# A change to a kernel

A Trainium2 kernel in Tile. Each change is traced through the code before it is run; then its result is given, and at the end why.

## The inputs

From the reference program:

~~~python
D_MODEL = 1024
BATCH = 1
SEQ = 256
DEPTH = 2
DN_HEADS = 4
DN_DK = 128
DN_DV = 128
DN_CONV = 4
DN_CHUNK = 64
DN_WIDTH = DN_HEADS * DN_DV
POOL_WINDOWS = (2, 4, 8, 16)
POOL_GROUP = 128
POOL_WIDTH = POOL_GROUP * len(POOL_WINDOWS)
SA_HEADS = 4
SA_HEAD_DIM = 128
SA_WIDTH = SA_HEADS * SA_HEAD_DIM
IDX_HEADS = 4
IDX_DIM = 64
TOPK_MAX = 256
Q_BLOCK = 128
ROPE_THETA = 10000.0
NORM_EPS = 1e-6
N_BRANCH = 3
BRANCH_WIDTH = 512
SPLIT_SIZES = (DN_WIDTH, DN_WIDTH, DN_WIDTH, DN_WIDTH, DN_HEADS, DN_HEADS,
               POOL_WIDTH, POOL_WIDTH,
               SA_WIDTH, SA_WIDTH, SA_WIDTH, SA_WIDTH, IDX_HEADS * IDX_DIM, IDX_DIM, IDX_HEADS,
               N_BRANCH * D_MODEL)
IN_WIDTH = sum(SPLIT_SIZES)
HEAD_DIM = 64
H_SB = 4
H_FOX = 4
H_MLA = 4
H_DIL = 4
N_HEADS_OUT = H_SB + H_FOX + H_MLA + H_DIL
D_MIX = N_HEADS_OUT * HEAD_DIM
MLA_Q_LORA = 256
MLA_KV_LORA = 128
MLA_NOPE = 64
MLA_ROPE = 32
MLA_V = HEAD_DIM
N_BR = len(DIL_BRANCHES)
N_GROUPS = 4
def setup_inputs(seed=0):
    out = dict(first_inputs(seed))
    for name, value in second_inputs(seed + 1).items():
        if name != "x":
            out[name + "_2"] = value
    return out
def setup_inputs(seed=0):
    import zlib
    import numpy as np
    out = dict(_drawn_inputs(seed))
    spreads = {}
    factors = {'gate_b': 7.077,
     'dn_onorm': 4.514,
     'q_norm': 8.0,
     'k_norm': 8.0,
     'b_forget_2': 8.0,
     'g_cq_2': 8.0,
     'g_ckv_2': 8.0,
     'g_head_2': 5.798,
     'b_group_2': 8.0,
     'b_expert_2': 6.697}
    for name, (base, spread) in spreads.items():
        noise = np.random.default_rng([zlib.crc32(name.encode()), seed]).standard_normal(out[name].shape)
        drawn = base * np.exp(spread * noise) if base else spread * noise
        out[name] = jnp.asarray(drawn.astype(out[name].dtype))
    for name, factor in factors.items():
        out[name] = (out[name] * factor).astype(out[name].dtype)
    return out
~~~

## The kernel

This version passes the check below. Parts that the changes do not touch are left out, as marked.

~~~python
import math
from contextlib import ExitStack, contextmanager
import numpy as np
import concourse.bass as bass
import concourse.tile as tile
from concourse import mybir
F32 = mybir.dt.float32
F32R = mybir.dt.float32r
BF16 = mybir.dt.bfloat16
I32 = mybir.dt.int32
AF = mybir.ActivationFunctionType
OP = mybir.AluOpType
AX = mybir.AxisListType
PSUM = bass.MemoryType.PSUM
T = 256
D = 1024
DEPTH = 2
NEG = -1.0e30
MARK = -3.0e38
SLOTS = 64
NE = 16
ALPHA = (2.0 * DEPTH) ** 0.25
THETA = 10000.0
TOPK = 64
MAGIC = 1597463007.0
RING = 5
OUT_ORDER = (0, 1, 4, 5, 2, 3, 6, 7)
ONE = dict(w4=14, w4s=2, w2=4, w2n=16, w2s=1, w1=14, w1s=3, hi=3, lo=3, pd=4, p=2, pn=2)
TWO = dict(w4=11, w4b=5, w2=4, w2a=5, w2b=5, w1=2, w1a=6, w1b=4, w1o=16, hi=3, lo=3, pd=2, p=1, pa=2, pb=3)
MOE = dict(w4=11, w2=6, w1=6, w=19, p=8)
def _rope(half):
    j = np.arange(half, dtype=np.float32)
    inv = (np.float32(THETA) ** (-(j / np.float32(half)))).astype(np.float32)
    ang = np.arange(T, dtype=np.float32)[:, None] * inv[None, :]
    c, s = np.cos(ang), np.sin(ang)
    lay = lambda a: a.reshape(2, 128, 2 * half).transpose(1, 0, 2).reshape(128, 4 * half)
    return lay(np.concatenate([c, c], 1)), lay(np.concatenate([-s, s], 1))
def _consts():
# ... lines 39 to 59 left out
    for s in (1, 2, 4, 8, 16, 32, 64):
        b["mt%d" % s] = ((i[:, None] // (2 * s) == i[None, :] // (2 * s)) & (i[:, None] // s % 2 == 0)
                         & (i[None, :] // s % 2 == 1)) * 1.0
    b["identb"] = np.eye(128)
    b["causal"] = np.where(i[None, :] <= i[:, None], 0.0, NEG)
    b["causal01"] = (i[None, :] <= i[:, None]) * 1.0
    b["sb_t"] = np.where(i[:, None] < i[None, :], 0.0, NEG)
# ... lines 67 to 76 left out
        cnt = np.minimum(t + 1, w).astype(np.float32)
# ... lines 78 to 81 left out
    for src, off, lst, dt in ((f, fo, fl, np.float32), (b, bo, bl, ml_dtypes.bfloat16)):
# ... lines 83 to 91 left out
_FO, _FC, _BO, _BC, _BANDA, _BANDB = _consts()
_PV = {}
_W1 = {}
_W2 = {}
def _lay_t(w):
    k, n = w.shape
    return list(w.reshape(k // 128, 128, n // 128, 128).transpose(2, 1, 0, 3).reshape(n // 128, 128, k))
def _lay_n(w, kk):
    k, n = w.shape
    c = w.reshape(k // 128, 128, n).transpose(1, 0, 2)
    return [c[:, i:i + kk].reshape(128, -1) for i in range(0, k // 128, kk)]
def _pieces(groups, index):
    out = []
    for name, ps in groups:
        index[name] = (len(out), [p.shape[1] for p in ps])
        for p in ps:
            if p.shape[1] < 1024:
                p = np.concatenate([p, np.zeros((128, 1024 - p.shape[1]), p.dtype)], 1)
            out.append(p)
    return np.stack(out)
def _first_pieces(start, n):
    widths = {i0 + j: w for i0, ws in _W1.values() for j, w in enumerate(ws)}
    return [(i, widths[i]) for i in range(start, start + n)]
def arrays(inputs):
    cols = []
    def add(name, a):
        a = np.asarray(a).reshape(-1, 128)
        _PV[name] = (sum(c.shape[0] for c in cols), a.shape[0])
        cols.append(a)
# ... lines 121 to 125 left out
    pv = np.ascontiguousarray(np.concatenate(cols, 0).T)
# ... lines 127 to 130 left out
    rv = np.ascontiguousarray(np.concatenate(rows))[None, :]
    wr = np.concatenate([inputs["w_group_2"], inputs["w_expert_2"]], axis=2)
    wr = np.ascontiguousarray(wr.reshape(DEPTH, 8, 128, 20).transpose(0, 2, 1, 3))
# ... lines 134 to 166 left out
class K:
    def __init__(self, tc, ctx, I, out, stop=None):
        self.tc, self.nc, self.I, self.out, self.stop = tc, tc.nc, I, out, stop
        nc = tc.nc
        pool = lambda name, bufs, **k: ctx.enter_context(tc.tile_pool(name=name, bufs=bufs, **k))
        self.cp = pool("const", 1)
        self.xp = pool("xp", 1)
        self.sm = pool("small", 2)
        self.ring = pool("ring", RING)
        ld = nc.sync.dma_start
        const = lambda name, n, dt=F32: self.cp.tile([128, n], dt, name=name)
        self.x = self.xp.tile([128, 2, D], F32, name="x")
        xin = I["x"][0].rearrange("(b p) d -> p b d", p=128)
        nf, nb, npv, nr = _FC.shape[1], _BC.shape[1], I["pv"].shape[1], I["rv"].shape[1]
        fc, bc, pv, rv = const("fc", nf), const("bc", nb, BF16), const("pv", npv), const("rv", nr)
        self.wr = self.cp.tile([128, DEPTH, 8, 20], F32, name="wr")
        self.early, self.loads, self.bufs = [], 0, ONE
        early = lambda n: self.early.extend(
            self.load(I["p1"][0, i, :, :w], w) for i, w in _first_pieces(len(self.early), n))
        for tb in range(2):
# ... lines 187 to 192 left out
        ld(rv, bass.AP(tensor=I["rv"].tensor, offset=I["rv"].offset, ap=[[0, 128], [1, nr]]))
# ... lines 194 to 198 left out
        self.pv = {k: pv[:, o:o + n] for k, (o, n) in _PV.items()}
        self.rv = []
# ... lines 201 to 206 left out
    def phase(self, name, bufs):
        with self.tc.tile_pool(name=name, bufs=1, reuse_waits="tile") as self.wp, \
                self.tc.tile_pool(name=name + "p", bufs=1, space=PSUM, reuse_waits="tile") as self.pp:
            self.bufs, self.sub, self.loads = bufs, "", 0
            yield
    def _t(self, tag, n, name, shape, dt):
        tag = tag + self.sub if tag + self.sub in self.bufs else tag
        t = self.wp.tile([128, n], dt, name=name, tag=tag, bufs=self.bufs[tag])
        if len(shape) < 2:
            return t
        t = t[:, :math.prod(shape)]
        letters = "abcd"[:len(shape)]
        return t.rearrange("p (%s) -> p %s" % (" ".join(letters), " ".join(letters)),
                           **dict(zip(letters[:-1], shape[:-1])))
    def w4(self, name, *shape, dt=F32):
        return self._t("w4", 1024, name, shape, dt)
    def w2(self, name, *shape, dt=F32):
        return self._t("w2", 512, name, shape, dt)
    def w1(self, name, *shape, dt=F32):
        return self._t("w1", 256, name, shape, dt)
    def big(self, name, n, dt=F32):
        ts = [self.w4(name, 4, T, dt=dt) for _ in range((n + 3) // 4)]
        return [ts[i // 4][:, i % 4] for i in range(n)]
    def s(self, name, *shape, bufs=2, dt=F32):
        return self.sm.tile([128] + list(shape), dt, name=name, bufs=bufs)
    def junk(self, n):
        return self.sm.tile([128, 256], BF16, name="junk", tag="junk" + self.sub, bufs=2)[:, :n]
    def bank(self, tag=None):
        if tag is None:
            tag = "p" + self.sub if "p" + self.sub in self.bufs else "p"
        return self.pp.tile([128, 512], F32, name=tag, tag=tag, bufs=self.bufs[tag])
    def dbank(self):
        return self.bank("pd")
    def bank4(self):
        return self.bank().rearrange("p (h n) -> p h n", h=4)
    def mm(self, out, lhsT, rhs, start, stop):
        self.nc.tensor.matmul(out, lhsT, rhs, start=start, stop=stop, skip_group_check=True)
    def mm3(self, out, lhsT, rhs, start, stop):
        self.mm(out, lhsT[0], rhs[0], start, False)
        self.mm(out, lhsT[0], rhs[1], False, False)
        self.mm(out, lhsT[1], rhs[0], False, stop)
    def tr(self, out, in_):
        n = in_.shape[0]
        self.nc.tensor.transpose(out, in_, self.c["ident"][:n, :n])
    def load(self, src, n=1024):
        more = self.bufs.get("w", 0)
        if self.loads % (RING + more) < RING:
            t = self.ring.tile([128, 1024], F32, name="w", tag="w")
        else:
            t = self.wp.tile([128, 1024], F32, name="w", tag="w", bufs=more)
        self.loads += 1
        self.nc.sync.dma_start(t[:, :n], src)
        return t[:, :n]
    def split(self, a, hi, lo):
        self.nc.scalar.copy(hi, a)
        self.nc.vector.tensor_tensor(lo, a, hi.bitcast(F32), op=OP.subtract)
    def piece(self, src, n):
        w = self.early.pop(0) if self.early else self.load(src, n)
        hi = self.wp.tile([128, 1024], F32R, name="hi", tag="hi", bufs=self.bufs["hi"])[:, :n]
        lo = self.wp.tile([128, 1024], F32R, name="lo", tag="lo", bufs=self.bufs["hi"])[:, :n]
        self.split(w, hi, lo)
        return hi, lo
    def group(self, blk, l, name):
        i0, ns = (_W1 if blk == 1 else _W2)[name]
        for j, n in enumerate(ns):
            yield self.piece(self.I["p%d" % blk][l, i0 + j, :, :n], n)
    def proj_t(self, blk, l, name, act, use, per=1):
        kk = len(act[0])
        i, ps = 0, None
        for hi, lo in self.group(blk, l, name):
            v = [a.rearrange("p (k n) -> p k n", k=kk) for a in (hi, lo)]
            for j in range(per):
# ... lines 279 to 287 left out
                i += 1
    def proj_n(self, blk, l, name, act, n, use, extra=None):
        kk = len(act[0])
        k, g, ps = 0, 0, None
# ... lines 292 to 309 left out
    def rsqrt(self, dst, a):
        V = self.nc.vector
        sh = list(a.shape)
        t = self.sm.tile(sh, F32, name="rsq_t", tag="rsq_t" + self.sub)
        h = self.sm.tile(sh, F32, name="rsq_h", tag="rsq_h" + self.sub)
        V.tensor_scalar(dst.bitcast(I32), a.bitcast(I32), -0.5, MAGIC, op0=OP.mult, op1=OP.add)
        V.tensor_scalar(h, a, -0.5, None, op0=OP.mult)
        for _ in range(3):
            V.tensor_tensor(t, dst, dst, op=OP.mult)
            V.tensor_tensor(t, t, h, op=OP.mult)
            V.scalar_tensor_tensor(dst, t, 1.5, dst, op0=OP.add, op1=OP.mult)
    def rstd(self, dst, a, scale, eps):
        self.nc.vector.tensor_scalar(a, a, scale, eps, op0=OP.mult, op1=OP.add)
        self.rsqrt(dst, a)
    def softplus(self, dst, src, shape):
        nc = self.nc
        t = self.s("sp", *shape)
        nc.scalar.activation(t, src, AF.Abs)
        nc.scalar.activation(t, t, AF.Exp, scale=-1.0)
        nc.scalar.activation(t, t, AF.Ln, bias=1.0)
        nc.vector.scalar_tensor_tensor(dst, src, 0.0, t, op0=OP.max, op1=OP.add)
    def affine(self, i, dst, ps, scale, bias):
        nc = self.nc
        if i % 2:
# ... lines 334 to 345 left out
    def transposed(self, src, name, scale=None, bias=None, keep=True, table=None):
        full = self.big(name, 8) if keep else None
        hi, lo = self.big(name + "h", 8, F32R), self.big(name + "l", 8, F32R)
        for c in range(8):
            ps = self.bank()[:, :T]
            for tb in range(2):
                self.tr(ps[:, tb * 128:(tb + 1) * 128], src[tb][:, c * 128:(c + 1) * 128])
            col = lambda a: None if a is None else a[:, c:c + 1]
            f = full[c] if keep else self.w1("trf")
            r = self.affine(c, f, ps, col(scale), col(bias))
            if c == 0 and table:
                p = self.nc.scalar.preload_act_table_set(table)
                self.tc.add_manual_dep(p.ins, r.ins.name, mybir.DependencyInfo(
                    mybir.DependencyClass.NoSync, mybir.DependencyReason.DATA), reason="table")
            self.split(f, hi[c], lo[c])
        return full, (hi, lo)
    def rope(self, dst, src, cos, sin, half):
        V = self.nc.vector
        n = src.shape[1]
        bc = lambda a: a[:, None, :].to_broadcast([128, n, a.shape[1]])
        t = self.w2("ropet")[:, :n * 2 * half].rearrange("p (n d) -> p n d", n=n)
        V.tensor_tensor(t[:, :, :half], src[:, :, half:], bc(sin[:, :half]), op=OP.mult)
        V.tensor_tensor(t[:, :, half:], src[:, :, :half], bc(sin[:, half:]), op=OP.mult)
        V.tensor_tensor(dst, src, bc(cos), op=OP.mult)
        return t
    def softmax(self, ps, scale, dst):
        V = self.nc.vector
# ... lines 373 to 393 left out
    def layer1(self, l):
        nc, I, c, b = self.nc, self.I, self.c, self.b
        V, A = nc.vector, nc.scalar
        x = self.x
        pv = {k[:-1]: v for k, v in self.pv.items() if k.endswith(str(l)) and not k[:-1].endswith("_2")}
        rv = self.rv[l]
        bank, bank4, w1, w2, w4, s = self.bank, self.bank4, self.w1, self.w2, self.w4, self.s
        tok = lambda i: slice(i * 128, (i + 1) * 128)
# ... lines 402 to 414 left out
        for tb in range(2):
            A.activation(h[tb], x[:, tb], AF.Square, accum_out=ss[:, tb:tb + 1])
        self.rstd(r, ss, 1.0 / D, 1e-6)
        for tb in range(2):
            V.tensor_scalar(h[tb], x[:, tb], r[:, tb:tb + 1], None, op0=OP.mult)
        _, hT = self.transposed(h, "hT", pv["norm_g"], keep=False)
# ... lines 421 to 441 left out
        def conv(g, i, ps):
            y = z[g][:, i]
            tap = lambda j: cw[:, j * 12 + g * 4 + i:j * 12 + g * 4 + i + 1]
            A.activation(y, ps, AF.Copy, scale=tap(3))
            for j in (2, 1, 0):
                d = 3 - j
                V.scalar_tensor_tensor(y[:, d:], ps[:, :T - d], tap(j), y[:, d:], op0=OP.mult, op1=OP.add)
        def silu2(dst, src, t):
            A.activation(t, src, AF.Tanh, scale=0.5)
            V.scalar_tensor_tensor(dst, t, 1.0, src, op0=OP.add, op1=OP.mult)
# ... lines 452 to 456 left out
        zT = lambda g, h, ch: z[g][:, h, tok(ch)]
        beta, ga, gg, ea, ng = s("beta", 2, 4), s("ga", 2, 4), s("gg", 2, 4), s("ea", 4), s("ng", 2, 4)
        A.activation(beta, ba[:, :, 0:4], AF.Tanh, scale=0.5)
        V.tensor_scalar(beta, beta, 0.5, 0.5, op0=OP.mult, op1=OP.add)
# ... lines 461 to 464 left out
        V.tensor_tensor(ng, gg, bc4(ea), op=OP.mult)
        V.tensor_scalar(gg, ng, -1.0, None, op0=OP.mult)
        self.sub = "n"
        ps = bank()
# ... lines 469 to 477 left out
        self.sub = "n"
        kt = [t4("kt0"), t4("kt1")]
        sq, sk, rq, rk = s("sq", 2, 4), s("sk", 2, 4), s("rq", 2, 4), s("rk", 2, 4)
        for g, dst in ((1, sk), (0, sq)):
# ... lines 482 to 494 left out
        V.tensor_tensor(br, beta, rk, op=OP.mult)
        V.tensor_tensor(tl, tl, rk[:, 0], op=OP.mult)
        V.scalar_tensor_tensor(nkb, eg[:, 1], -1.0, br[:, 1], op0=OP.mult, op1=OP.mult)
        V.tensor_scalar(sv, beta, 0.5, None, op0=OP.mult)
        V.tensor_scalar(rq, rq, 128.0 ** -0.5, None, op0=OP.mult)
        m4 = lambda m: (c if m in c else b)[m][:, None, :].to_broadcast([128, 4, 128])
        LT, AT, TT, TN = [], [], [], []
        for ch in range(2):
# ... lines 503 to 515 left out
            L = t4("L")
# ... lines 517 to 528 left out
            V.tensor_tensor(tn, tn, m4("ident"), op=OP.add)
            V.scalar_tensor_tensor(tt, lt, -1.0, m4("mt1"), op0=OP.mult, op1=OP.mult)
            V.tensor_tensor(tt, tt, m4("ident"), op=OP.add)
# ... lines 532 to 535 left out
        for st in (2, 4, 8, 16, 32, 64):
# ... lines 537 to 563 left out
        ps = bank4()
# ... lines 565 to 567 left out
        ps = bank4()
# ... lines 569 to 571 left out
        ps = bank4()
# ... lines 573 to 575 left out
        ps = bank4()
# ... lines 577 to 580 left out
        ps = bank4()
# ... lines 582 to 585 left out
        on = [t4("on0"), t4("on1")]
# ... lines 587 to 597 left out
        V.tensor_tensor(rq2, rq, rq, op=OP.mult)
        V.tensor_tensor(so, so, rq2, op=OP.mult)
        self.rstd(ro, so, 1.0 / 128, 1e-6)
        V.tensor_tensor(ro, ro, rq, op=OP.mult)
        V.tensor_scalar(ro, ro, 0.5, None, op0=OP.mult)
        for ch in range(2):
            V.tensor_tensor(on[ch], on[ch], ro[:, ch, :, None].to_broadcast([128, 4, 128]), op=OP.mult)
        self.sub = ""
# ... lines 606 to 630 left out
        for qb in range(2):
            S = 128 * (qb + 1)
# ... lines 633 to 675 left out
        def gates(n):
            gt[n] = self.big("gt", 8)
            pt("g%d" % n, lambda j, ps: A.activation(gt[n][j], ps, AF.Tanh, scale=0.5,
                                                     bias=hgb[:, n * 8 + j:n * 8 + j + 1]))
        def branch(n, br, last):
            act = ([br[0][:, j] for j in range(4)], [br[1][:, j] for j in range(4)])
            def use(i, ps):
                if n == 1:
                    V.scalar_tensor_tensor(mg[i], gt[n][i], 1.0, ps, op0=OP.add, op1=OP.mult)
                    return
                t = w1("mt")
                V.scalar_tensor_tensor(t, gt[n][i], 1.0, ps, op0=OP.add, op1=OP.mult)
                V.tensor_tensor(mg[i], mg[i], t, op=OP.add)
                if last:
                    self.split(mg[i], mgs[0][i], mgs[1][i])
            self.proj_t(1, l, "b%d" % n, act, use, per=2)
# ... lines 692 to 697 left out
        for qb in range(2):
# ... lines 699 to 703 left out
            mk = self.sm.tile([128, T], BF16, name=f"mk{qb}")
# ... lines 705 to 708 left out
        self.sub = "s"
        oc = (w4("och", 4, T, dt=F32R), w4("ocl", 4, T, dt=F32R))
        for h in range(4):
            pT = w2("pT")
            pst = bank()
            for qb in range(2):
                S = 128 * (qb + 1)
# ... lines 716 to 730 left out
        self.sub = ""
# ... lines 732 to 744 left out
        branch(0, oa, True)
        def use(hf, tb, ps):
            cs = slice(hf * 512, (hf + 1) * 512)
            V.scalar_tensor_tensor(x[:, tb, cs], ps, 0.5, x[:, tb, cs], op0=OP.mult, op1=OP.add)
        self.proj_n(1, l, "out", mgs, 512, use)
    def layer2(self, l, xT, xs):
        nc, I, c, b = self.nc, self.I, self.c, self.b
        V, A = nc.vector, nc.scalar
        pv = {k[:-3]: v for k, v in self.pv.items() if k.endswith("_2" + str(l))}
        rv = self.rv[l]
        bank, bank4, w1, w2, w4, s = self.bank, self.bank4, self.w1, self.w2, self.w4, self.s
        half = lambda h: slice((h % 2) * 64, (h % 2) * 64 + 64)
        tok = lambda i: slice(i * 128, (i + 1) * 128)
# ... lines 758 to 777 left out
        def heads(scale, logits, nbr=1):
            pts = []
            for j in range(2):
                pt_ = (w4("pt2")[:, :768], w2("pt1")[:, :384]) if nbr == 3 else (w2("pt")[:, :384],)
                at = lambda br: pt_[br // 2][:, (br % 2) * 384:(br % 2) * 384 + 384]
                for qb in range(2):
                    S = 128 * (qb + 1)
# ... lines 785 to 803 left out
        def weigh(g, pts, values):
            parts = []
            for j in range(2):
                lst = []
                for br, p in enumerate(pts[j]):
                    lst.append((values(j, 0, br), p[:, 0:256], 0))
                    lst.append((values(j, 1, br), p[:, 256:384], 128))
                parts.append(lst)
            pv_pair(g, parts)
        def attend(g, scale, logits, values):
            weigh(g, heads(scale, logits), values)
        sbqk = w4("sbqk", 4, T)
        pt("sbqk", lambda i, ps: A.activation(sbqk[:, i], ps, AF.Copy, scale=0.125) if i < 2
           else V.tensor_copy(sbqk[:, i], ps))
        self.sub = "a"
# ... lines 819 to 832 left out
                    V.tensor_tensor(a[:, o:o + 128], a[:, o:o + 128], c["striu"], op=OP.mult)
# ... lines 834 to 840 left out
        self.sub = ""
        vv = w4("vv", 2, 512)
        pn("vv", 512, lambda g, tb, ps: A.copy(vv[:, tb], ps))
        self.sub = "a"
# ... lines 845 to 847 left out
        self.sub = ""
# ... lines 849 to 869 left out
        self.sub = "b"
        wuq = self.load(I["w_uq_2"][l].rearrange("(k p) n -> p k n", p=128), 768).rearrange("p (k n) -> p k n", k=2)
        wkv = self.load(I["w_ukv_2"][l], 512)
        mq, mk, mv = w4("mq", 4, T), w4("mk", 4, T), w2("mv", 2, 256)
        for tb in range(2):
# ... lines 875 to 896 left out
        for hp in range(2):
            def logits(j, qb, ps, br):
                h = 2 * hp + j
                self.mm(ps, mq[0:96, h, tok(qb)], mk[0:96, h, :128 * (qb + 1)], True, False)
                self.mm(ps[:, tok(qb)], b["identb"], b["causal"], False, True)
            attend(4 + hp, 96.0 ** -0.5, logits, lambda j, i, br: mv[:, i, (2 * hp + j) * 64:(2 * hp + j) * 64 + 64])
        self.sub = ""
# ... lines 904 to 925 left out
        self.sub = "b"
        for hp in range(2):
            def logits(j, qb, ps, br):
                m = br * 2 + hp
                self.mm(ps, rot(m)[half(j), tok(qb)], rot(6 + m)[half(j), :128 * (qb + 1)], br in (0, 2), False)
                dm = b["dil%d" % br]
                self.mm(ps, b["identb"], dm[:, 128:384] if qb else dm[:, 0:128], False, br > 0)
            pts.append(heads(0.125, logits, 3))
        self.sub = ""
# ... lines 935 to 937 left out
        self.sub = "a"
# ... lines 939 to 942 left out
        for hp in range(2):
            uf = []
            for j in range(2):
# ... lines 946 to 949 left out
                uf.append(u)
            def logits(j, qb, ps, br):
                h = 2 * hp + j
                self.mm(ps, fqk[half(h), hp, tok(qb)], fqk[half(h), 2 + hp, :128 * (qb + 1)], True, False)
                if qb:
                    self.mm(ps[:, 0:128], lf[:, 0, h:h + 1].to_broadcast([128, 128]), c["stril"], False, False)
                    self.mm(ps[:, 0:128], uf[j][:, tok(1)], c["ones"], False, False)
                self.mm(ps[:, tok(qb)], uf[j][:, tok(qb)], c["stril"], False, False)
                self.mm(ps[:, tok(qb)], b["identb"], b["causal"], False, True)
            attend(2 + hp, 1.0, logits, lambda j, i, br: vv[:, i, 256 + (2 * hp + j) * 64:256 + (2 * hp + j) * 64 + 64])
        self.sub = ""
        for i in (3, 4):
            pn("d%d" % i, 512 if i < 4 else 256, use_d(i))
        self.sub = "b"
        for hp in range(2):
            def values(j, i, br):
                o = br * 256 + (2 * hp + j) * 64
                return dv[i][:, o:o + 64]
            weigh(6 + hp, pts[hp], values)
        self.sub = ""
        po = [[self.bank(t) for _ in range(2)] for t in ("pd", "pb")]
        for hf in range(2):
            for tb in range(2):
                for k in range(4):
                    self.mm(po[hf][tb][:, tok(k)], xT[hf * 4 + k][:, tok(tb)], c["alpha_i"], k == 0, False)
        pieces = self.group(2, l, "out")
        for i in range(0, 8, 2):
            for hf in range(2):
                hi, lo = next(pieces)
                v = [a.rearrange("p (k n) -> p k n", k=2) for a in (hi, lo)]
                for j in range(2):
                    f = act[OUT_ORDER[i + j]]
                    for tb in range(2):
                        self.mm3(po[hf][tb], (f[0][:, tok(tb)], f[1][:, tok(tb)]), (v[0][:, j], v[1][:, j]),
                                 False, i + j == 7)
        for hf in range(2):
            for tb in range(2):
                (A.copy if tb else V.tensor_copy)(self.x[:, tb, hf * 512:(hf + 1) * 512], po[hf][tb])
        self.norm([self.x[:, 0], self.x[:, 1]])
    def norm(self, z):
        V = self.nc.vector
        st, mv, r, nm = self.s("bst", 2, 2, 6), self.s("bmv", 2, 2), self.s("brs", 2), self.s("bnm", 1)
        for tb in range(2):
            for i in range(2):
                V.bn_stats(st[:, tb, i], z[tb][:, i * 512:(i + 1) * 512])
            V.bn_aggr(mv[:, tb], st[:, tb])
        self.rstd(r, mv[:, :, 1], 1.0, 1e-5)
        V.scalar_tensor_tensor(nm, mv[:, 1, 0:1], -1.0, r[:, 1:2], op0=OP.mult, op1=OP.mult)
        self.nc.scalar.activation(z[1], z[1], AF.Identity, scale=r[:, 1:2], bias=nm)
        V.tensor_scalar(z[0], z[0], mv[:, 0, 0:1], r[:, 0:1], op0=OP.subtract, op1=OP.mult)
    def first_of(self, eq, rev, n, name):
        V = self.nc.vector
        V.tensor_tensor(eq, eq, rev[:, None, :].to_broadcast([128, 2, n]), op=OP.mult)
        m = self.s(name, 2, bufs=1)
        V.tensor_reduce(m, eq, axis=AX.X, op=OP.max)
        V.tensor_tensor(eq, eq, m[:, :, None].to_broadcast([128, 2, n]), op=OP.is_equal)
    def moe(self, l, zh, x1):
        tc, nc, I, c, b = self.tc, self.nc, self.I, self.c, self.b
        V, A_ = nc.vector, nc.scalar
        pv = {k[:-3]: v for k, v in self.pv.items() if k.endswith("_2" + str(l))}
        rv = self.rv[l]
        bank, w1, w2, w4 = self.bank, self.w1, self.w2, self.w4
        tok = lambda i: slice(i * 128, (i + 1) * 128)
        sm = lambda name, *sh: self.s("e" + name, *sh, bufs=1)
        zs = []
        for tb in range(2):
            p = (w4("zsh", dt=F32R), w4("zsl", dt=F32R))
            self.split(zh[tb], *p)
            zs.append(p)
        lg = sm("lg", 2, 20)
        ps = bank()
        for tb in range(2):
            for k in range(8):
                self.mm(ps[:, tb * 20:tb * 20 + 20], x1[k][:, tok(tb)], self.wr[:, l, k], k == 0, k == 7)
        V.tensor_tensor(lg, ps[:, 0:40].rearrange("p (b n) -> p b n", b=2),
                        rv["b_route"][:, None, :].to_broadcast([128, 2, 20]), op=OP.add)
        g, e = lg[:, :, 0:4], lg[:, :, 4:20]
        bc = lambda a, n: a[:, :, None].to_broadcast([128, 2, n])
        gm, gs, gw = sm("gm", 2), sm("gs", 2), sm("gw", 2)
        V.tensor_reduce(gm, g, axis=AX.X, op=OP.max)
        gx, goh = sm("gx", 2, 4), sm("goh", 2, 4)
        V.tensor_tensor(goh, g, bc(gm, 4), op=OP.is_equal)
        V.tensor_tensor(gx, g, bc(gm, 4), op=OP.subtract)
        A_.activation(gx, gx, AF.Exp)
        V.tensor_reduce(gs, gx, axis=AX.X, op=OP.add)
# ... lines 1035 to 1044 left out
        V.tensor_reduce(t1, em, axis=AX.X, op=OP.max)
        V.tensor_tensor(o1, em, bc(t1, 16), op=OP.is_equal)
        self.first_of(o1, c["rev16"], 16, "f1")
        V.scalar_tensor_tensor(em, o1, MARK, em, op0=OP.mult, op1=OP.add)
        V.tensor_reduce(t2, em, axis=AX.X, op=OP.max)
        V.tensor_tensor(o2, em, bc(t2, 16), op=OP.is_equal)
        self.first_of(o2, c["rev16"], 16, "f2")
        A = sm("A", 2, 16)
        V.tensor_tensor(A, o1, o2, op=OP.add)
        ps = bank()
        self.mm(ps[:, 0:16], c["striu"], A[:, 0], True, False)
        self.mm(ps[:, 16:32], c["striu"], A[:, 1], False, False)
        self.mm(ps[:, 16:32], c["ones"], A[:, 0], False, False)
        self.mm(ps[:, 32:48], c["ones"], A[:, 0], False, False)
        self.mm(ps[:, 32:48], c["ones"], A[:, 1], False, True)
        pos, pa, cnt = sm("pos", 2, 16), sm("pa", 2, 16), sm("cnt", 16)
        V.tensor_copy(pos, ps[:, 0:32].rearrange("p (b n) -> p b n", b=2))
        V.tensor_copy(cnt, ps[:, 32:48])
        V.scalar_tensor_tensor(pa, pos, 1.0, A, op0=OP.add, op1=OP.mult)
        V.tensor_scalar(pa, pa, -1.0, None, op0=OP.add)
        Ds = []
        for tb in range(2):
            d_ = w4("D", NE, SLOTS, dt=F32R)
            V.tensor_tensor(d_, c["slot"][:, None, :].to_broadcast([128, NE, SLOTS]),
                            pa[:, tb, :, None].to_broadcast([128, NE, SLOTS]), op=OP.is_equal)
            Ds.append(d_)
        g1, g2 = sm("g1", 2), sm("g2", 2)
        V.tensor_tensor(g2, t2, t1, op=OP.subtract)
        A_.activation(g2, g2, AF.Exp)
        V.tensor_scalar(g1, g2, 1.0, None, op0=OP.add)
        V.reciprocal(g1, g1)
        V.tensor_tensor(g1, g1, gw, op=OP.mult)
        V.tensor_tensor(g2, g2, g1, op=OP.mult)
        G, G2 = sm("G", 2, 16), sm("G2", 2, 16)
        V.tensor_tensor(o1, o1, bc(g1, 16), op=OP.mult)
        V.tensor_tensor(o2, o2, bc(g2, 16), op=OP.mult)
        V.tensor_tensor(G, o1, o2, op=OP.add)
        V.scalar_tensor_tensor(G2, pos, float(SLOTS), G, op0=OP.is_ge, op1=OP.mult)
        ov = zh
        for t in ov:
            nc.gpsimd.memset(t, 0.0)
        self.overflow(l, cnt, G2, x1, ov)
        acc = [[bank() for _ in range(2)] for _ in range(2)]
        for tb in range(2):
            for hf in range(2):
                for k in range(4):
                    self.mm(acc[tb][hf][:, tok(k)], x1[hf * 4 + k][:, tok(tb)], c["alpha_i"], k == 0, False)
        for e0 in range(0, NE, 4):
            xg = self.big("xg", 8)
            for k in range(8):
                ps = bank()[:, 0:256]
                for tb in range(2):
                    d_ = Ds[tb][:, e0:e0 + 4]
                    self.mm(ps, zs[tb][0][:, tok(k)], d_, tb == 0, False)
                    self.mm(ps, zs[tb][1][:, tok(k)], d_, False, tb == 1)
                self.affine(k, xg[k], ps, pv["ln1_g"][:, k:k + 1], pv["ln1_b"][:, k:k + 1])
            for e in range(e0, e0 + 4, 2):
                hTs = []
                for e_ in (e, e + 1):
# ... lines 1104 to 1115 left out
                    for f in range(4):
                        self.tr(ps[:, f], a[:, tok(f)])
                    t = w1("t", 4, 64)
                    A_.activation(t, ps[:, :, 0:64], AF.Tanh, scale=0.5)
                    V.scalar_tensor_tensor(t, t, 1.0, ps[:, :, 0:64], op0=OP.add, op1=OP.mult)
                    hT = w1("hTe", 4, 64)
                    V.tensor_tensor(hT, t, ps[:, :, 64:128], op=OP.mult)
                    hTs.append(hT)
                gt = bank()
                pair = lambda tb: Ds[tb][:, e:e + 2].rearrange("p a n -> p (a n)").bitcast(F32)
                for tb in range(2):
                    self.tr(gt[:, tok(tb)], pair(tb))
                for tb in range(2):
                    self.mm(gt[:, 256:258], pair(tb), G[:, tb, e:e + 2], tb == 0, tb == 1)
                gT = w1("gT", dt=F32R)
                V.tensor_copy(gT, gt[:, 0:256])
                gs_ = self.s("gslot", 1)
# ... lines 1133 to 1135 left out
                for hf in range(2):
                    cs = slice(hf * 512, (hf + 1) * 512)
                    ps = self.bank()
                    for f in range(4):
                        for j in range(2):
                            self.mm(ps[j * 64:j * 64 + 64], hTs[j][:, f], wc[j][f][:, 0, cs], f == 0, f == 3)
                    yh, yl = w2("yh", dt=F32R), w2("yl", dt=F32R)
                    A_.activation(yh, ps, AF.Copy, scale=gs_)
                    V.scalar_tensor_tensor(yl, ps, gs_, yh.bitcast(F32), op0=OP.mult, op1=OP.subtract)
                    for tb in range(2):
                        self.mm(acc[tb][hf], gT[:, tok(tb)], yh, False, False)
                        self.mm(acc[tb][hf], gT[:, tok(tb)], yl, False, e == NE - 2)
        for tb in range(2):
            for hf in range(2):
                cs = slice(hf * 512, (hf + 1) * 512)
                V.tensor_tensor(ov[tb][:, cs], acc[tb][hf], ov[tb][:, cs], op=OP.add)
    def load_w(self, src, k):
        t = self.load(src.rearrange("(k p) n -> p k n", p=128) if k > 1 else src)
        return t.rearrange("p (k n) -> p k n", k=k)
    def overflow(self, l, cnt, G2, x1, ov):
        tc, nc, I = self.tc, self.nc, self.I
        V = nc.vector
        mx = self.sm.tile([128, 1], F32, name="mxc", bufs=1)
        mi = self.sm.tile([128, 1], I32, name="mxi", bufs=1)
        V.tensor_reduce(mx, cnt, axis=AX.X, op=OP.max)
        V.tensor_copy(mi, mx)
        n = nc.values_load(mi[0:1, 0:1], skip_runtime_bounds_check_because="compared only")
        scr = [self.w4("oscr", 8, 128) for _ in range(2)]
        w = self.w4("ow")
        g = self.sm.tile([128, 2, 1], F32, name="ovg", bufs=1)
        ht, y = self.w2("oht", 2, T), self.w2("oy")
        acc = [[self.bank() for _ in range(2)] for _ in range(2)]
        ps = self.bank().rearrange("p (a n) -> p a n", a=2)
        with tc.If(n > SLOTS):
            with tc.For_i(0, NE, 1) as e:
                V.tensor_copy(g, G2[:, :, bass.ds(e, 1)])
                for f in range(4):
                    for i, n_ in enumerate(("w1_2", "w3_2")):
                        src = I[n_][l][bass.ds(e, 1), :, f * 128:(f + 1) * 128]
                        nc.sync.dma_start(scr[i], src.rearrange("a (k p) n -> p (a k) n", p=128))
                        for k in range(8):
                            self.mm(ps[:, i], scr[i][:, k], x1[k], k == 0, k == 7)
                    h, t = ht[:, 0], ht[:, 1]
                    nc.scalar.activation(t, ps[:, 0], AF.Tanh, scale=0.5)
                    V.scalar_tensor_tensor(t, t, 1.0, ps[:, 0], op0=OP.add, op1=OP.mult)
                    V.tensor_tensor(h, t, ps[:, 1], op=OP.mult)
                    nc.sync.dma_start(w, I["w2_2"][l][bass.ds(e, 1), f * 128:(f + 1) * 128, :].rearrange(
                        "a p n -> p (a n)"))
                    for tb in range(2):
                        for hf in range(2):
                            self.mm(acc[tb][hf], h[:, tb * 128:(tb + 1) * 128],
                                    w[:, hf * 512:(hf + 1) * 512], f == 0, f == 3)
                for tb in range(2):
                    for hf in range(2):
                        cs = slice(hf * 512, (hf + 1) * 512)
                        V.tensor_scalar(y, acc[tb][hf], g[:, tb], 0.5, op0=OP.mult, op1=OP.mult)
                        V.tensor_tensor(ov[tb][:, cs], ov[tb][:, cs], y, op=OP.add)
    def run(self):
        nc, tc = self.nc, self.tc
        out = self.out.rearrange("(b p) d -> p b d", p=128)
        fin = lambda y: [nc.sync.dma_start(out[:, i], y[i]) for i in range(2)]
        x = self.x
        with self.phase("one", ONE):
            for l in range(DEPTH):
                self.layer1(l)
                if self.stop == ("a", l):
                    return fin([x[:, 0], x[:, 1]])
        tok = [x[:, 0], x[:, 1]]
        aff = (None, None)
        for l in range(DEPTH):
            pv = {k[:-3]: v for k, v in self.pv.items() if k.endswith("_2" + str(l))}
            with self.phase(f"two{l}", TWO):
                xT, xs = self.transposed(tok, "xT", *aff, table="natural_log_exp_and_others")
                self.layer2(l, xT, xs)
            with self.phase(f"moe{l}", MOE):
                x1 = self.chan(tok, "x1", pv["ln1_g"], pv["ln1_b"])
                if self.stop == ("m", l):
                    return self.untranspose(x1, fin)
                self.moe(l, tok, x1)
                aff = (pv["ln2_g"], pv["ln2_b"])
                self.norm(tok)
                if self.stop == ("b", l) or l + 1 == DEPTH:
                    return self.untranspose(self.chan(tok, "xT", *aff), fin)
    def chan(self, src, name, scale, bias):
        full = self.big(name, 8)
        for c in range(8):
            ps = self.bank()[:, :T]
            for tb in range(2):
                self.tr(ps[:, tb * 128:(tb + 1) * 128], src[tb][:, c * 128:(c + 1) * 128])
            self.affine(c, full[c], ps, scale[:, c:c + 1], bias[:, c:c + 1])
        return full
    def untranspose(self, xT, fin):
        y = [self.w4("y0"), self.w4("y1")]
        for tb in range(2):
            for hf in range(2):
                ps = self.bank()
                for k in range(4):
                    self.tr(ps[:, k * 128:(k + 1) * 128], xT[hf * 4 + k][:, tb * 128:(tb + 1) * 128])
                (self.nc.scalar.copy if hf else self.nc.vector.tensor_copy)(y[tb][:, hf * 512:(hf + 1) * 512], ps)
        fin(y)
def kernel(**inputs):
# ... lines 1237 to 1241 left out
    for name, a in host.items():
        aps[name] = nc.dram_tensor("in_" + name, a.shape, mybir.dt.from_np(a.dtype), kind="ExternalInput").ap()
    out = nc.dram_tensor("out_0", (1, T, D), F32, kind="ExternalOutput").ap()
# ... lines 1245 to 1249 left out
~~~

## The check

Each version is built for the chip and then run in the instruction-level simulator with its race detector on. The run must end, and the outputs must be finite and agree with the reference within bounds. A version can fail by a data race, a semaphore race, a deadlock, NaN or inf, wrong values, a read of memory that it has not written, or a refusal by the build. The simulator fills memory that was never written with NaN and refuses most reads of bytes that still belong to an earlier tile. Tile gives a tile its slot at its first write; tiles of one tag take their slots in the order in which the code first writes them, while other ready work may be reordered; a deadlock over slots is found when the kernel is built.

## Change 1, to the kernel above

~~~diff
--- before.py
+++ after.py
@@ -27,7 +27,7 @@
 OUT_ORDER = (0, 1, 4, 5, 2, 3, 6, 7)
 ONE = dict(w4=14, w4s=2, w2=4, w2n=16, w2s=1, w1=14, w1s=3, hi=3, lo=3, pd=4, p=2, pn=2)
 TWO = dict(w4=11, w4b=5, w2=4, w2a=5, w2b=5, w1=2, w1a=6, w1b=4, w1o=16, hi=3, lo=3, pd=2, p=1, pa=2, pb=3)
-MOE = dict(w4=11, w2=6, w1=6, w=19, p=8)
+MOE = dict(w4=8, w4d=6, w2=6, w1=6, w=19, p=4, pacc=4)
 def _rope(half):
     j = np.arange(half, dtype=np.float32)
     inv = (np.float32(THETA) ** (-(j / np.float32(half)))).astype(np.float32)
@@ -60,6 +60,8 @@
     for s in (1, 2, 4, 8, 16, 32, 64):
         b["mt%d" % s] = ((i[:, None] // (2 * s) == i[None, :] // (2 * s)) & (i[:, None] // s % 2 == 0)
                          & (i[None, :] // s % 2 == 1)) * 1.0
+    b["striub"] = (i[:, None] < i[None, :]) * 1.0
+    b["onesb"] = np.ones((128, 128))
     b["identb"] = np.eye(128)
     b["causal"] = np.where(i[None, :] <= i[:, None], 0.0, NEG)
     b["causal01"] = (i[None, :] <= i[:, None]) * 1.0
@@ -967,6 +969,17 @@
                 return dv[i][:, o:o + 64]
             weigh(6 + hp, pts[hp], values)
         self.sub = ""
+        wr = self.wr[:, l]
+        gw, cs, cb = s("gw", 8, 20, bufs=1), s("rcs", 20, bufs=1), s("rcb", 20, bufs=1)
+        V.tensor_tensor(gw, wr, pv["ln1_g"][:, :, None].to_broadcast([128, 8, 20]), op=OP.mult)
+        ps = bank()
+        for k in range(8):
+            self.mm(ps[:, 0:20], c["ones"], gw[:, k], k == 0, False)
+        for k in range(8):
+            self.mm(ps[:, 20:40], pv["ln1_b"][:, k:k + 1].to_broadcast([128, 128]), wr[:, k], False, k == 7)
+        V.tensor_copy(cs, ps[:, 0:20])
+        V.tensor_tensor(cb, ps[:, 20:40], rv["b_route"], op=OP.add)
+        self.router = gw, cs, cb
         po = [[self.bank(t) for _ in range(2)] for t in ("pd", "pb")]
         for hf in range(2):
             for tb in range(2):
@@ -984,45 +997,58 @@
                                  False, i + j == 7)
         for hf in range(2):
             for tb in range(2):
-                (A.copy if tb else V.tensor_copy)(self.x[:, tb, hf * 512:(hf + 1) * 512], po[hf][tb])
-        self.norm([self.x[:, 0], self.x[:, 1]])
-    def norm(self, z):
+                A.copy(self.x[:, tb, hf * 512:(hf + 1) * 512], po[hf][tb])
+    def norm(self, src, dst, extra=None):
         V = self.nc.vector
-        st, mv, r, nm = self.s("bst", 2, 2, 6), self.s("bmv", 2, 2), self.s("brs", 2), self.s("bnm", 1)
+        st, mv, r, nm = self.s("bst", 2, 2, 6), self.s("bmv", 2, 2), self.s("brs", 2), self.s("bnm", 2)
         for tb in range(2):
             for i in range(2):
-                V.bn_stats(st[:, tb, i], z[tb][:, i * 512:(i + 1) * 512])
+                V.bn_stats(st[:, tb, i], src[tb][i])
             V.bn_aggr(mv[:, tb], st[:, tb])
         self.rstd(r, mv[:, :, 1], 1.0, 1e-5)
-        V.scalar_tensor_tensor(nm, mv[:, 1, 0:1], -1.0, r[:, 1:2], op0=OP.mult, op1=OP.mult)
-        self.nc.scalar.activation(z[1], z[1], AF.Identity, scale=r[:, 1:2], bias=nm)
-        V.tensor_scalar(z[0], z[0], mv[:, 0, 0:1], r[:, 0:1], op0=OP.subtract, op1=OP.mult)
+        V.scalar_tensor_tensor(nm, mv[:, :, 0], -1.0, r, op0=OP.mult, op1=OP.mult)
+        if extra:
+            extra(mv[:, :, 0], r)
+        for i in range(2):
+            cs = slice(i * 512, (i + 1) * 512)
+            V.tensor_scalar(dst[0][:, cs], src[0][i], r[:, 0:1], nm[:, 0:1], op0=OP.mult, op1=OP.add)
+            self.nc.scalar.activation(dst[1][:, cs], src[1][i], AF.Identity, scale=r[:, 1:2], bias=nm[:, 1:2])
     def first_of(self, eq, rev, n, name):
         V = self.nc.vector
         V.tensor_tensor(eq, eq, rev[:, None, :].to_broadcast([128, 2, n]), op=OP.mult)
         m = self.s(name, 2, bufs=1)
         V.tensor_reduce(m, eq, axis=AX.X, op=OP.max)
         V.tensor_tensor(eq, eq, m[:, :, None].to_broadcast([128, 2, n]), op=OP.is_equal)
-    def moe(self, l, zh, x1):
+    def moe(self, l, x):
         tc, nc, I, c, b = self.tc, self.nc, self.I, self.c, self.b
         V, A_ = nc.vector, nc.scalar
         pv = {k[:-3]: v for k, v in self.pv.items() if k.endswith("_2" + str(l))}
-        rv = self.rv[l]
         bank, w1, w2, w4 = self.bank, self.w1, self.w2, self.w4
         tok = lambda i: slice(i * 128, (i + 1) * 128)
         sm = lambda name, *sh: self.s("e" + name, *sh, bufs=1)
-        zs = []
-        for tb in range(2):
-            p = (w4("zsh", dt=F32R), w4("zsl", dt=F32R))
-            self.split(zh[tb], *p)
-            zs.append(p)
+        half = lambda t: [[a[:, 0:512], a[:, 512:1024]] for a in t]
+        gw, cs, cb = self.router
         lg = sm("lg", 2, 20)
-        ps = bank()
+        zT = [w4("zT", 4, T) for _ in range(2)]
+        for k in range(0, 8, 2):
+            ps = bank().rearrange("p (a n) -> p a n", a=2)
+            for i in range(2):
+                for tb in range(2):
+                    self.tr(ps[:, i, tok(tb)], x[tb][:, tok(k + i)])
+            (V.tensor_copy if k % 4 else A_.copy)(zT[k // 4][:, k % 4:k % 4 + 2], ps)
+        pl = bank()
         for tb in range(2):
             for k in range(8):
-                self.mm(ps[:, tb * 20:tb * 20 + 20], x1[k][:, tok(tb)], self.wr[:, l, k], k == 0, k == 7)
-        V.tensor_tensor(lg, ps[:, 0:40].rearrange("p (b n) -> p b n", b=2),
-                        rv["b_route"][:, None, :].to_broadcast([128, 2, 20]), op=OP.add)
+                self.mm(pl[:, tb * 20:tb * 20 + 20], zT[k // 4][:, k % 4, tok(tb)], gw[:, k], k == 0, k == 7)
+        def logits(mu, r):
+            nmu = sm("nmu", 2)
+            V.tensor_scalar(nmu, mu, -1.0, None, op0=OP.mult)
+            for tb in range(2):
+                V.scalar_tensor_tensor(lg[:, tb], cs, nmu[:, tb:tb + 1], pl[:, tb * 20:tb * 20 + 20],
+                                       op0=OP.mult, op1=OP.add)
+                V.scalar_tensor_tensor(lg[:, tb], lg[:, tb], r[:, tb:tb + 1], cb, op0=OP.mult, op1=OP.add)
+        zh = [w4("zh"), w4("zh")]
+        self.norm(half(x), zh, logits)
         g, e = lg[:, :, 0:4], lg[:, :, 4:20]
         bc = lambda a, n: a[:, :, None].to_broadcast([128, 2, n])
         gm, gs, gw = sm("gm", 2), sm("gs", 2), sm("gw", 2)
@@ -1049,25 +1075,31 @@
         V.tensor_reduce(t2, em, axis=AX.X, op=OP.max)
         V.tensor_tensor(o2, em, bc(t2, 16), op=OP.is_equal)
         self.first_of(o2, c["rev16"], 16, "f2")
-        A = sm("A", 2, 16)
+        A = self.sm.tile([128, 2, 16], BF16, name="eA", bufs=1)
         V.tensor_tensor(A, o1, o2, op=OP.add)
         ps = bank()
-        self.mm(ps[:, 0:16], c["striu"], A[:, 0], True, False)
-        self.mm(ps[:, 16:32], c["striu"], A[:, 1], False, False)
-        self.mm(ps[:, 16:32], c["ones"], A[:, 0], False, False)
-        self.mm(ps[:, 32:48], c["ones"], A[:, 0], False, False)
-        self.mm(ps[:, 32:48], c["ones"], A[:, 1], False, True)
+        self.mm(ps[:, 0:16], b["striub"], A[:, 0], True, False)
+        self.mm(ps[:, 16:32], b["striub"], A[:, 1], False, False)
+        self.mm(ps[:, 16:32], b["onesb"], A[:, 0], False, False)
+        self.mm(ps[:, 32:48], b["onesb"], A[:, 0], False, False)
+        self.mm(ps[:, 32:48], b["onesb"], A[:, 1], False, True)
         pos, pa, cnt = sm("pos", 2, 16), sm("pa", 2, 16), sm("cnt", 16)
         V.tensor_copy(pos, ps[:, 0:32].rearrange("p (b n) -> p b n", b=2))
         V.tensor_copy(cnt, ps[:, 32:48])
         V.scalar_tensor_tensor(pa, pos, 1.0, A, op0=OP.add, op1=OP.mult)
         V.tensor_scalar(pa, pa, -1.0, None, op0=OP.add)
-        Ds = []
+        self.sub = "d"
+        Ds = [w4("D", NE, SLOTS, dt=F32R) for _ in range(2)]
+        for e0 in range(0, NE, 4):
+            for tb in range(2):
+                V.tensor_tensor(Ds[tb][:, e0:e0 + 4], c["slot"][:, None, :].to_broadcast([128, 4, SLOTS]),
+                                pa[:, tb, e0:e0 + 4, None].to_broadcast([128, 4, SLOTS]), op=OP.is_equal)
+        zs = []
         for tb in range(2):
-            d_ = w4("D", NE, SLOTS, dt=F32R)
-            V.tensor_tensor(d_, c["slot"][:, None, :].to_broadcast([128, NE, SLOTS]),
-                            pa[:, tb, :, None].to_broadcast([128, NE, SLOTS]), op=OP.is_equal)
-            Ds.append(d_)
+            p = (w4("zsh", dt=F32R), w4("zsl", dt=F32R))
+            self.split(zh[tb], *p)
+            zs.append(p)
+        self.sub = ""
         g1, g2 = sm("g1", 2), sm("g2", 2)
         V.tensor_tensor(g2, t2, t1, op=OP.subtract)
         A_.activation(g2, g2, AF.Exp)
@@ -1080,15 +1112,17 @@
         V.tensor_tensor(o2, o2, bc(g2, 16), op=OP.mult)
         V.tensor_tensor(G, o1, o2, op=OP.add)
         V.scalar_tensor_tensor(G2, pos, float(SLOTS), G, op0=OP.is_ge, op1=OP.mult)
-        ov = zh
-        for t in ov:
-            nc.gpsimd.memset(t, 0.0)
-        self.overflow(l, cnt, G2, x1, ov)
-        acc = [[bank() for _ in range(2)] for _ in range(2)]
-        for tb in range(2):
-            for hf in range(2):
-                for k in range(4):
-                    self.mm(acc[tb][hf][:, tok(k)], x1[hf * 4 + k][:, tok(tb)], c["alpha_i"], k == 0, False)
+        acc = [[bank("pacc") for _ in range(2)] for _ in range(2)]
+        def residual():
+            x1 = self.chan(zh, "x1", pv["ln1_g"], pv["ln1_b"])
+            for t in x:
+                nc.gpsimd.memset(t, 0.0)
+            self.overflow(l, cnt, G2, x1, x)
+            for tb in range(2):
+                for hf in range(2):
+                    for k in range(4):
+                        self.mm(acc[tb][hf][:, tok(k)], x1[hf * 4 + k][:, tok(tb)], c["alpha_i"], k == 0, False)
+                    self.mm(acc[tb][hf], c["ident"], x[tb][:, hf * 512:(hf + 1) * 512], False, False)
         for e0 in range(0, NE, 4):
             xg = self.big("xg", 8)
             for k in range(8):
@@ -1121,6 +1155,8 @@
                     hT = w1("hTe", 4, 64)
                     V.tensor_tensor(hT, t, ps[:, :, 64:128], op=OP.mult)
                     hTs.append(hT)
+                if e == 0:
+                    residual()
                 gt = bank()
                 pair = lambda tb: Ds[tb][:, e:e + 2].rearrange("p a n -> p (a n)").bitcast(F32)
                 for tb in range(2):
@@ -1145,10 +1181,7 @@
                     for tb in range(2):
                         self.mm(acc[tb][hf], gT[:, tok(tb)], yh, False, False)
                         self.mm(acc[tb][hf], gT[:, tok(tb)], yl, False, e == NE - 2)
-        for tb in range(2):
-            for hf in range(2):
-                cs = slice(hf * 512, (hf + 1) * 512)
-                V.tensor_tensor(ov[tb][:, cs], acc[tb][hf], ov[tb][:, cs], op=OP.add)
+        self.norm(acc, x)
     def load_w(self, src, k):
         t = self.load(src.rearrange("(k p) n -> p k n", p=128) if k > 1 else src)
         return t.rearrange("p (k n) -> p k n", k=k)
@@ -1163,8 +1196,8 @@
         scr = [self.w4("oscr", 8, 128) for _ in range(2)]
         w = self.w4("ow")
         g = self.sm.tile([128, 2, 1], F32, name="ovg", bufs=1)
-        ht, y = self.w2("oht", 2, T), self.w2("oy")
-        acc = [[self.bank() for _ in range(2)] for _ in range(2)]
+        ht, t, y = self.w4("oht", 4, T), self.w1("ot"), self.w2("oy")
+        acc = [self.bank() for _ in range(2)]
         ps = self.bank().rearrange("p (a n) -> p a n", a=2)
         with tc.If(n > SLOTS):
             with tc.For_i(0, NE, 1) as e:
@@ -1175,20 +1208,21 @@
                         nc.sync.dma_start(scr[i], src.rearrange("a (k p) n -> p (a k) n", p=128))
                         for k in range(8):
                             self.mm(ps[:, i], scr[i][:, k], x1[k], k == 0, k == 7)
-                    h, t = ht[:, 0], ht[:, 1]
                     nc.scalar.activation(t, ps[:, 0], AF.Tanh, scale=0.5)
                     V.scalar_tensor_tensor(t, t, 1.0, ps[:, 0], op0=OP.add, op1=OP.mult)
-                    V.tensor_tensor(h, t, ps[:, 1], op=OP.mult)
-                    nc.sync.dma_start(w, I["w2_2"][l][bass.ds(e, 1), f * 128:(f + 1) * 128, :].rearrange(
-                        "a p n -> p (a n)"))
+                    V.tensor_tensor(ht[:, f], t, ps[:, 1], op=OP.mult)
+                for hf in range(2):
+                    cs = slice(hf * 512, (hf + 1) * 512)
+                    for f in range(0, 4, 2):
+                        src = I["w2_2"][l][bass.ds(e, 1), f * 128:(f + 2) * 128, cs]
+                        nc.sync.dma_start(w.rearrange("p (k n) -> p k n", k=2),
+                                          src.rearrange("a (k p) n -> p (a k) n", p=128))
+                        for i in range(2):
+                            for tb in range(2):
+                                self.mm(acc[tb], ht[:, f + i, tb * 128:(tb + 1) * 128],
+                                        w[:, i * 512:(i + 1) * 512], f + i == 0, f + i == 3)
                     for tb in range(2):
-                        for hf in range(2):
-                            self.mm(acc[tb][hf], h[:, tb * 128:(tb + 1) * 128],
-                                    w[:, hf * 512:(hf + 1) * 512], f == 0, f == 3)
-                for tb in range(2):
-                    for hf in range(2):
-                        cs = slice(hf * 512, (hf + 1) * 512)
-                        V.tensor_scalar(y, acc[tb][hf], g[:, tb], 0.5, op0=OP.mult, op1=OP.mult)
+                        V.tensor_scalar(y, acc[tb], g[:, tb], 0.5, op0=OP.mult, op1=OP.mult)
                         V.tensor_tensor(ov[tb][:, cs], ov[tb][:, cs], y, op=OP.add)
     def run(self):
         nc, tc = self.nc, self.tc
@@ -1208,12 +1242,12 @@
                 xT, xs = self.transposed(tok, "xT", *aff, table="natural_log_exp_and_others")
                 self.layer2(l, xT, xs)
             with self.phase(f"moe{l}", MOE):
-                x1 = self.chan(tok, "x1", pv["ln1_g"], pv["ln1_b"])
                 if self.stop == ("m", l):
-                    return self.untranspose(x1, fin)
-                self.moe(l, tok, x1)
+                    z = [self.w4("zh"), self.w4("zh")]
+                    self.norm([[a[:, 0:512], a[:, 512:1024]] for a in tok], z)
+                    return self.untranspose(self.chan(z, "x1", pv["ln1_g"], pv["ln1_b"]), fin)
+                self.moe(l, tok)
                 aff = (pv["ln2_g"], pv["ln2_b"])
-                self.norm(tok)
                 if self.stop == ("b", l) or l + 1 == DEPTH:
                     return self.untranspose(self.chan(tok, "xT", *aff), fin)
     def chan(self, src, name, scale, bias):
~~~

### Trace

1. The diff in order.
 - `MOE`: `w4` 11→8, new `w4d=6`, `p` 8→4, new `pacc=4`.
 - `_consts`: bf16 `striub` and `onesb`, 128 columns each.
 - `layer2`: router sums `gw`, `rcs`, `rcb` through one `p` bank.
 - `layer2` end: four ACT copies into `x`; the norm call is gone.
 - `norm(src, dst, extra)`: separate source and destination, `bnm` widened to 2.
 - `moe` head: `zT`, `pl`, `logits`, `zh`.
 - `A` becomes bf16; `Ds` and `zs` move to tag `w4d`.
 - `acc` moves to `pacc`; `residual()` is called at `e == 0`; the final norm reads `acc`.
 - `overflow`: `oht` on w4, `ot` on w1, two `acc` banks, w2 reloaded per half.
 - `run`: `moe(l, tok)`; `stop` path rewritten.

2. PSUM and SBUF totals. PSUM in the MoE phase is 4 + 4 = 8 banks, the whole of it. SBUF tags in MOE: 14·4096 + 6·2048 + 6·1024 + 19·4096 = 153600 bytes. ONE has 16·4096 + 21·2048 + 17·1024 + 6·4096 = 150528. The largest phase therefore grows by 3072 bytes, with 512 more in `bc` and roughly 1 KiB in `small`. The widths of `fc`, `pv`, `rv` and the whole `small` pool depend on left-out lines, so the total cannot be formed. Some risk remains.

3. Router constants. `b["striub"]` is `i[:, None] < i[None, :]`, so `out[m]` sums rows p < m, a count of earlier tokens. The loop over `(b, bo, bl, ml_dtypes.bfloat16)` takes every entry of `b`; how the bytes are loaded is left out.

4. `layer2` sums. `ps = bank()` with `sub` "" takes tag `p` (one slot). The first matmul has start on columns 0:20 and clears the bank's bits. k = 1..7 add. Columns 20:40 start with False: does the first of them add to stale data? The Trainium skill's PSUM page says a matmul without the flag overwrites where the bit is clear, and the k = 0 matmul cleared the entire bank, so it overwrites and then adds. The stationary operand `pv["ln1_b"][:, k:k + 1].to_broadcast([128, 128])` gives sum over p of b·W on every partition. `cs` is the sum of g·W, `cb` is b·W plus `b_route`. Each Vector read has one PSUM input. The values sit in `sm`, which outlives the phase. With `bufs=1`, layer 1's `gw` is written in `layer2(1)`, after `moe(0)` read the earlier one.

5. Name shadowing in `moe`: `gw, cs, cb = self.router`, later `gw = sm("gw", 2)` and `cs = slice(...)`. Does `logits` see a rebound `cs`? `self.norm(half(x), zh, logits)` calls it at once, before either rebinding, and the `pl` matmuls also come first. The tile names differ too ("gw" against "egw"). `rv` is dropped from `moe`; whether a left-out line uses it cannot be seen.

6. `zT`. k = 0: transposes of columns 0:128 and 128:256 of both token blocks fill `ps[:, 0]` and `ps[:, 1]`, copied to `zT[0][:, 0:2]`. k = 2 goes to `zT[0][:, 2:4]`; k = 6 goes to `zT[1][:, 2:4]`. All eight parts are written before `pl` reads `zT[k // 4][:, k % 4, tok(tb)]`. In `pl`, the start at tb = 1 clears bits of the finished tb = 0 group; the data stays. `lg = r·(x·gw − mu·cs) + cb` equals the logits of the normalised, scaled, shifted row. Cancellation is only that of the row mean in fp32, so no visible change.

7. `norm`. `nm = −mean·r` of shape [128, 2]; `dst = src·r + nm` for both blocks. `rstd` alters only `mv[:, :, 1]`, so `mv[:, :, 0]` handed to `extra` is intact. In the last call `src` is `acc`, read by Vector and Scalar in PSUM, which both may do; the accesses to one bank are tracked and ordered by Tile.

8. Slots of tag `w4` (8). First writes: zT 0,1; zh 2,3; xg 4,5; x1 6,7; then in overflow oscr, oscr, oht, ow need four. zT ended with the `pl` matmuls. zh's last readers are `self.split(zh[tb], *p)` and the transposes of `chan(zh, "x1", ...)`; both precede the `If` and depend on nothing in it. So 2 + 2 slots come free: exactly enough, no cycle. The xg of e0 = 4 reuses slots after the block. Tag `w4d`: two D and four zs, six slots, never recycled in the phase.

9. Tag `p` (4). Live in `residual`: overflow `acc` 2 and `ps` 1; chan uses one at a time. At `e == 0` the hT tiles have already left their banks for SBUF. `gt` follows. No holder waits on a later taker. `w1` (6): two `hTe` live, `ot`, then `gT`; fits on the printed lines. Lines 1104 to 1115 are left out.

10. Weight tiles. Ring plus `w` is 24 slots. Weights of experts 0 and 1 may be held across the `If`; would overflow need one of these slots? Its DMAs write `scr` and `w = self.w4("ow")`, not this tag. The loads for expert 2 wait for readers that do not wait on them.

11. Accumulation in `acc`. k = 0 clears the bank; k = 1..3 overwrite their own columns with alpha·x1; then `self.mm(acc[tb][hf], c["ident"], x[tb][:, ...], False, False)` adds the overflow. `residual()` stands ahead of the first `gT` matmul in code, so both `yh` and `yl` add after it. The pair at `e == 14` stops the group. The old Vector addition of `ov` is covered by the identity matmul.

12. `x` as overflow buffer. `nc.gpsimd.memset(t, 0.0)` erases x. Readers of the old x (transposes, `bn_stats`, both normalisations) precede it in trace, so Tile orders them. The matmul reads x after the memset and the conditional additions. The final norm writes x after that. GpSimd touches only SBUF here.

13. `overflow` body. `ht[:, f]` is filled for f = 0..3 before the second stage. The source `[1, 256, 512]` becomes [128, 2, 512], matching `w`. hf = 0: f = 0, i = 0 starts; f = 2, i = 1 stops. `acc[tb]` is read into `y` before hf = 1 restarts it, an order Tile keeps. The 0.5 and `g` factors remain.

14. bf16 `A`: values 0 and 1, an elementwise add and no reduction. Counts up to 256 are summed in fp32, exact. `Ds` slices of 4 experts cover 0..15 before any read by `gt`.

15. Weighing. No printed line yields a fault. The riskiest new access is the reuse of the zT and zh slots by overflow tiles inside the `If`, closed by `chan(zh, "x1", ...)` standing before `self.overflow(...)`. The remaining doubt is the unsummed SBUF total and left-out names. The forecast is that the version will pass.

Verdict before the run: it passes the check (chance of passing: 80 in 100).

### Result

The version passed the check.

## Why change 1 passed

A near version deadlocked:

~~~text
DeadlockException: Deadlock detected!
Tile p_9900 (needed by I-9941, InstMatmult from kernel.py::245) is waiting for a slot of tag 'p' (without tag= or offset=, a tile's tag is its name) of pool 'moe0p' (bufs=4); all of that tag's slots are held by p_9897, p_9898, p_9899, p_9901.
If the tiles on a line above must be live at the same time, raise bufs= for their tag or give some of them another tag.
  line 1276, in kernel: with tile.TileContext(nc) as tc, ExitStack() as ctx:
~~~

From that version to this one (the hunks that bear on the fault; 3 others are left out):

~~~diff
--- before.py
+++ after.py
@@ -1195,6 +1197,6 @@
         w = self.w4("ow")
         g = self.sm.tile([128, 2, 1], F32, name="ovg", bufs=1)
-        ht, y = self.w2("oht", 2, T), self.w2("oy")
-        acc = [[self.bank() for _ in range(2)] for _ in range(2)]
+        ht, t, y = self.w4("oht", 4, T), self.w1("ot"), self.w2("oy")
+        acc = [self.bank() for _ in range(2)]
         ps = self.bank().rearrange("p (a n) -> p a n", a=2)
         with tc.If(n > SLOTS):
@@ -1207,18 +1209,19 @@
                         for k in range(8):
                             self.mm(ps[:, i], scr[i][:, k], x1[k], k == 0, k == 7)
-                    h, t = ht[:, 0], ht[:, 1]
                     nc.scalar.activation(t, ps[:, 0], AF.Tanh, scale=0.5)
                     V.scalar_tensor_tensor(t, t, 1.0, ps[:, 0], op0=OP.add, op1=OP.mult)
-                    V.tensor_tensor(h, t, ps[:, 1], op=OP.mult)
-                    nc.sync.dma_start(w, I["w2_2"][l][bass.ds(e, 1), f * 128:(f + 1) * 128, :].rearrange(
-                        "a p n -> p (a n)"))
+                    V.tensor_tensor(ht[:, f], t, ps[:, 1], op=OP.mult)
+                for hf in range(2):
+                    cs = slice(hf * 512, (hf + 1) * 512)
+                    for f in range(0, 4, 2):
+                        src = I["w2_2"][l][bass.ds(e, 1), f * 128:(f + 2) * 128, cs]
+                        nc.sync.dma_start(w.rearrange("p (k n) -> p k n", k=2),
+                                          src.rearrange("a (k p) n -> p (a k) n", p=128))
+                        for i in range(2):
+                            for tb in range(2):
+                                self.mm(acc[tb], ht[:, f + i, tb * 128:(tb + 1) * 128],
+                                        w[:, i * 512:(i + 1) * 512], f + i == 0, f + i == 3)
                     for tb in range(2):
-                        for hf in range(2):
-                            self.mm(acc[tb][hf], h[:, tb * 128:(tb + 1) * 128],
-                                    w[:, hf * 512:(hf + 1) * 512], f == 0, f == 3)
-                for tb in range(2):
-                    for hf in range(2):
-                        cs = slice(hf * 512, (hf + 1) * 512)
-                        V.tensor_scalar(y, acc[tb][hf], g[:, tb], 0.5, op0=OP.mult, op1=OP.mult)
+                        V.tensor_scalar(y, acc[tb], g[:, tb], 0.5, op0=OP.mult, op1=OP.mult)
                         V.tensor_tensor(ov[tb][:, cs], ov[tb][:, cs], y, op=OP.add)
     def run(self):
~~~

The place most easily broken is the bank count inside `overflow`, now that `p` is 4 in `MOE` and the other four banks belong to `pacc`. Deciding rule, from the message: tiles of one tag that must be live together cannot outnumber its `bufs`.

In the near version `acc = [[self.bank() for _ in range(2)] for _ in range(2)]` asks for four banks and `ps` for a fifth. All four `acc` banks carry sums from `f == 0` to `f == 3`, while `ps` is rewritten for each `f`. None can be freed, so five tiles meet four slots.

The message names tag `p`, `bufs=4`, a waiting matmul for p_9900, and holders p_9897, p_9898, p_9899 and p_9901. In order of the `bank()` calls these are likely `acc[0][0]`, `acc[0][1]`, `acc[1][0]` and `ps`, with p_9900 as `acc[1][1]`; the message does not name them so.

This version uses `acc = [self.bank() for _ in range(2)]`: three banks. That is possible because `ht[:, f]` keeps all four blocks in SBUF, and `hf` becomes the outer loop, reading each half of `w2_2` separately and emptying `acc` into `ov` before the next half.

The kernel before the change held the same five banks, but its `p=8` had room.

On a chip. No chip run of this version is shown, and a pass in the simulator leaves that open.

The trace in hindsight. The forecast was right. Step 9 decided it: "overflow `acc` 2 and `ps` 1", three of four `p` banks, with `chan` taking one at a time. Step 13 supports it by showing that each half is read out before the next one restarts. The result settles step 2's open SBUF total: it fits. It also settles, as far as the check goes, the doubts in steps 5 and 9 about `rv` in left-out code and lines 1104 to 1115. Steps 2, 3, 5 and 9 rested partly on left-out lines and said so. No message shows whether the test's data entered the `If` body; a run with an overflowing expert is not run as far as the evidence goes.

To carry over. When a PSUM tag's `bufs` is cut to give banks to another tag, recount the tiles of that tag that every helper keeps live together, including those used only inside a conditional block.
